# A change to a kernel

A Trainium2 kernel in Tile for eight cores. Each change is traced through the code before it is run; then its result is given, and at the end why.

## The inputs

From the reference program:

~~~python
D_MODEL = 1024
BATCH = 1
SEQ = 512
DEPTH = 1
GLA_HEADS = 4
GLA_QK = D_MODEL // 2
GLA_V = D_MODEL
GLA_DK = GLA_QK // GLA_HEADS
GLA_DV = GLA_V // GLA_HEADS
GLA_LOWRANK = 16
GLA_LOGIT_NORM = 16.0
HGRN_EXPAND = 128
HGRN_HEADS = D_MODEL // HGRN_EXPAND
HGRN_K = D_MODEL
HGRN_V = D_MODEL
HGRN_DV = HGRN_V // HGRN_HEADS
D_FF = ((8 * D_MODEL // 3 + 255) // 256) * 256
CONV_W = 3
CHUNK = 64
EPS = 1e-6
IN_SIZES = (GLA_QK, GLA_QK, GLA_V, GLA_V, GLA_LOWRANK,
            HGRN_K, HGRN_K, HGRN_V, HGRN_V, D_MODEL, D_MODEL)
D_IN = sum(IN_SIZES)
kernel_name = "hybrid_gla_hgrn2_convffn_adaln"
_drawn_inputs = setup_float32
def setup_float32(seed: int = 0) -> dict:
    key = jax.random.key(0)
    ks = jax.random.split(key, 20)
    def nrm(k, shape, scale):
        return jax.random.normal(k, shape, jnp.float32) * scale
    return {
        "x": nrm(ks[0], (BATCH, SEQ, D_MODEL), 1.0),
        "c": nrm(ks[1], (BATCH, D_MODEL), 1.0),
        "w_ada": nrm(ks[2], (DEPTH, D_MODEL, 6 * D_MODEL), 0.5 * D_MODEL ** -0.5),
        "b_ada": nrm(ks[3], (DEPTH, 6 * D_MODEL), 0.02),
        "norm_mix_w": 1.0 + nrm(ks[4], (DEPTH, D_MODEL), 0.02),
        "w_in": nrm(ks[5], (DEPTH, D_MODEL, D_IN), D_MODEL ** -0.5),
        "w_gk2": nrm(ks[6], (DEPTH, GLA_LOWRANK, GLA_QK), GLA_LOWRANK ** -0.5),
        "b_gk2": nrm(ks[7], (DEPTH, GLA_QK), 0.1),
        "gla_norm_w": 1.0 + nrm(ks[8], (DEPTH, GLA_DV), 0.02),
        "hgrn_lb": nrm(ks[9], (DEPTH + 1, HGRN_K), 0.1),
        "hgrn_norm_w": 1.0 + nrm(ks[10], (DEPTH, HGRN_DV), 0.02),
        "w_out": nrm(ks[11], (DEPTH, D_MODEL, D_MODEL), D_MODEL ** -0.5),
        "norm_ffn_w": 1.0 + nrm(ks[12], (DEPTH, D_MODEL), 0.02),
        "w_up": nrm(ks[13], (DEPTH, D_MODEL, 2 * D_FF), D_MODEL ** -0.5),
        "conv_w": nrm(ks[14], (DEPTH, CONV_W, 2 * D_FF), CONV_W ** -0.5),
        "conv_b": nrm(ks[15], (DEPTH, 2 * D_FF), 0.02),
        "w_down": nrm(ks[16], (DEPTH, D_FF, D_MODEL), D_FF ** -0.5),
        "final_norm_w": 1.0 + nrm(ks[17], (D_MODEL,), 0.02),
    }
def setup_float32(seed=0):
    import zlib
    import numpy as np
    out = dict(_drawn_inputs(seed))
    spreads = {}
    factors = {'b_ada': 2.736,
     'norm_mix_w': 8.0,
     'w_gk2': 2.728,
     'b_gk2': 8.0,
     'gla_norm_w': 27.145,
     'hgrn_lb': 8.0,
     'hgrn_norm_w': 22.985,
     'norm_ffn_w': 22.748,
     'conv_b': 21.99,
     'final_norm_w': 8.503}
    for name, (base, spread) in spreads.items():
        noise = np.random.default_rng([zlib.crc32(name.encode()), seed]).standard_normal(out[name].shape)
        drawn = base * np.exp(spread * noise) if base else spread * noise
        out[name] = __import__('jax').numpy.asarray(drawn.astype(out[name].dtype))
    for name, factor in factors.items():
        out[name] = (out[name] * factor).astype(out[name].dtype)
    return out
def setup_inputs():
    return {k: jnp.asarray(v).astype(jnp.bfloat16) for k, v in setup_float32(0).items()}
~~~

## The kernel

This version passes the check below.

~~~python
import numpy as np
import ml_dtypes
from concourse import mybir
import concourse.bass as bass
from concourse.alu_op_type import AluOpType as OP
BF = mybir.dt.bfloat16
F32 = mybir.dt.float32
ACT = mybir.ActivationFunctionType
AX = mybir.AxisListType
R8 = ("core_a", "core_b", "hbm")
R4 = ("core_a", "core_b")
EPS = 1e-6
OFF = dict(gq=0, gk=512, gv=1024, gg=2048, glr=3072, hq=3088, hf=4112, hi=5136, hg=6160, ma=7184, mb=8208)
def input_shard_spec():
    return {
        "c": (None, R8),
        "w_ada": (None, R8, None),
        "w_gk2": (None, None, R4),
        "b_gk2": (None, R4),
        "gla_norm_w": (None, "hbm"),
        "hgrn_lb": (None, R8),
    }
def kernel(tc, ins, outs):
    nc = tc.nc
    v, s, g, te = nc.vector, nc.scalar, nc.gpsimd, nc.tensor
    out = outs[0]
    NH, TN = 2, 256
    PC = ((0, 0, 32), (1, 0, 16), (1, 16, 16))
    pid = nc.sync.partition_id()
    ident_np = np.eye(128, dtype=np.float32).astype(ml_dtypes.bfloat16)
    pp_ = np.arange(128)[:, None] % 64
    mask_np = np.tile((np.arange(64)[None, :] >= pp_).astype(np.int16), (1, 4))
    sel_np = (np.arange(8)[:, None] // 2 == np.arange(8)[None, :] // 2).astype(np.float32) / 2
    ident_d = nc.inline_tensor(ident_np, name="c_ident")
    mask_d = nc.inline_tensor(mask_np, name="c_mask")
    sel_d = nc.inline_tensor(sel_np, name="c_sel")
    JM = ((0, 128), (1, 128), (2, 96))
    with tc.sbuf_pool(name="sb", bufs=1) as sb, tc.sbuf_pool(name="wk", bufs=1) as wk, \
            tc.psum_pool(name="ps", bufs=1) as ps, tc.manual_schedule(engines={
                mybir.EngineType.Activation, mybir.EngineType.SP, mybir.EngineType.DVE, mybir.EngineType.Pool, mybir.EngineType.PE}):
        def pj(name, shape=(128, 512), dt=F32):
            return ps.tile(list(shape), dt, name=name, tag="pj", bufs=3)
        def la(name, shape=(128, 512), dt=F32):
            return ps.tile(list(shape), dt, name=name, tag="la", bufs=2)
        def tl(name, shape, dt=F32, **kw):
            return sb.tile(list(shape), dt, name=name, **kw)
        def wt(name, shape, dt=F32, **kw):
            return wk.tile(list(shape), dt, name=name, **kw)
        c_sb = tl("c_sb", (128, 1), BF)
        c_act = tl("c_act", (128, 1), BF)
        wada = tl("wada", (128, 6144), BF, tag="wd")
        x_sb = tl("x_sb", (128, 4, 1024), BF, tag="xw")
        xo = tl("xo", (64, 1024), BF)
        xoT = tl("xoT", (128, 8, 64))
        hT = tl("hT", (128, 8, 512), BF)
        rowsA = tl("rowsA", (56, 128), BF)
        rowsB = tl("rowsB", (19, 128), BF)
        gt0 = tl("gt0", (1, 8))
        gt1 = tl("gt1", (1, 8))
        vec = tl("vec", (128, 80))
        cvr = tl("cvr", (8, 384), BF)
        cvv = tl("cvv", (128, 3, 8))
        ident = tl("ident", (128, 128), BF)
        mask = tl("mask", (128, 4, 64), mybir.dt.int16)
        rst = tl("rst", (128, 512))
        sel = tl("sel", (128, 8))
        wrow = tl("wrow", (128, 256), BF)
        one1024 = tl("one1024", (128, 128), BF)
        epsc = tl("epsc", (128, 1))
        wglr = tl("wglr", (128, 8, 32), BF)
        wgk0 = tl("wgk0", (16, 128), BF)
        wgs = tl("wgs", (128, 128), BF)
        whh = tl("whh", (128, 8, 2, 128), BF)
        wqk = tl("wqk", (128, 8, 2, 128), BF)
        wv = tl("wv", (128, 8, 2, 128), BF)
        wg = tl("wg", (128, 8, 4, 128), BF)
        wout = tl("wout", (128, 8, 1024), BF)
        wup = tl("wup", (128, 8, 2, 352), BF)
        adap = tl("adap", (128, 48))
        adag0 = tl("adag0", (128, 8, 16))
        adag1 = tl("adag1", (128, 8, 32))
        ada = tl("ada", (128, 48))
        ss = [tl(f"ss{h}", (128, 2)) for h in range(NH)]
        sx = [tl(f"sx{h}", (128, 2, 2)) for h in range(NH)]
        ssg = [tl(f"ssg{h}", (128, 8, 2)) for h in range(NH)]
        merged = [tl(f"merged{h}", (128, 8, 32), BF) for h in range(NH)]
        mg = [tl(f"mg{h}", (128, 8, 32), BF) for h in range(NH)]
        h2 = [[tl(f"h2{h}{i}", (128, 4, 32), BF) for i in range(2)] for h in range(NH)]
        H2 = [[tl(f"H2{h}{i}", (128, 8, 4, 32), BF) for i in range(2)] for h in range(NH)]
        hres = [tl(f"hres{h}", (128, 8, 32)) for h in range(NH)]
        hrs = [tl(f"hrs{h}", (128, 2, 8, 32), BF) for h in range(NH)]
        act = [[tl(f"act{p}{j}", (128, 8 * PC[p][2]), BF) for j in range(3)] for p in range(3)]
        pd = [[tl(f"pd{p}{q}", (128, 8, 4, PC[p][2]), BF) for q in range(2)] for p in range(3)]
        rv = [[tl(f"rv{p}{q}", (128, 8, 4, PC[p][2]), BF) for q in range(2)] for p in range(3)]
        fin = [tl(f"fin{h}", (128, 256), BF) for h in range(NH)]
        fin = [fin[0][:], fin[1][0:64], fin[1][64:128]]
        allt = [tl(f"allf{h}", (128, 8, 256), BF) for h in range(NH)]
        allf = [allt[0][:], allt[1][0:64], allt[1][64:128]]
        fmod = tl("fmod", (128, 8))
        gfb = tl("gfb", (128, 8), BF)
        identf = tl("identf", (128, 128))
        gfr = tl("gfr", (128, 1024), BF)
        shared = [adag0, adag1] + ssg + mg + H2[0] + H2[1] + rv[0] + rv[1] + rv[2] + allt
        with tc.collective(replica_groups=[list(range(8))], shared_outs=[t[:] for t in shared], sems=len(shared) + 4) as cc:
            semi = iter(cc.sems)
            def xchg(dst, src, **kw):
                sm = next(semi)
                n = cc.remote_dma_broadcast_einops(dst, src, remote_sem=sm, **kw)
                cc.wait_inc(sm, n, acquire=[dst])
            D = nc.sync.dma_start
            GD = nc.gpsimd.dma_start
            gate_i = [0]
            def gate(dep):
                i = gate_i[0]
                gate_i[0] += 1
                D(out=gt1[0:1, i:i + 1], in_=dep)
            D(out=c_sb[:], in_=ins["c"].rearrange("o p -> p o"))
            D(out=wada[:, 0:2048], in_=ins["w_ada"][0, :, 0:2048])
            D(out=rowsA[0:48, :], in_=ins["b_ada"][0].rearrange("(k p) -> k p", p=128))
            D(out=rowsA[48:56, :], in_=ins["norm_mix_w"][0].rearrange("(k p) -> k p", p=128))
            xr = ins["x"][0].rearrange("(a p) d -> p a d", p=128)
            for a in range(4):
                D(out=x_sb[:, a, :], in_=xr[:, a, :])
            W = ins["w_in"][0].rearrange("(k p) c -> p k c", p=128)
            GD(out=ident[:], in_=ident_d[:])
            g.memset(wglr[:], 0.0)
            GD(out=wgk0[:], in_=ins["w_gk2"][0])
            zz = tl("zz", (128, 128), BF)
            epsr = tl("epsr", (1, 128))
            oner = tl("oner", (1, 32))
            nhalf = tl("nhalf", (128, 1))
            g.memset(nhalf[:], -0.5)
            v.memset(epsr[:], EPS)
            v.memset(oner[:], 1.0)
            v.memset(cvr[:], 0.0)
            v.memset(zz[:], 0.0)
            v.memset(one1024[:], 1.0 / 1024)
            g.tensor_copy(identf[:], ident[:])
            v.memset(epsc[:], EPS)
            v.memset(wgs[:], 0.0)
            def warm(dep, n):
                pw = ps.tile([128, 512], F32, name="pw", tag="u", bufs=1)
                for _ in range(n):
                    te.matmul(pw[:], zz[:, 0:128], dep, start=True, stop=True)
            s.activation(c_act[:], c_sb[:], ACT.Silu)
            s.preload_act_table_set("natural_log_exp_and_others")
            rs = tl("rs", (128, 2, 4))
            lnx = tl("lnx", (128, 4))
            rstd = tl("rstd", (128, 4))
            pa = la("pa", (128, 16))
            for i in range(16):
                te.matmul(pa[:, i:i + 1], wada[:, i * 128:i * 128 + 128], c_act[:], start=True, stop=True)
            v.tensor_copy(adap[:, 0:16], pa[:])
            sm0 = next(semi)
            n0 = cc.remote_dma_broadcast_einops(adag0[:], adap[:, 0:16], remote_sem=sm0, repeat="R p f -> S p R f")
            g.tensor_copy(gt0[0:1, 0:1], adap[0:1, 0:1])
            GD(out=wglr[:, :, 0:16], in_=W[:, :, OFF["glr"]:OFF["glr"] + 16])
            gate(gt0[0:1, 0:1])
            cc.wait_inc(sm0, n0, acquire=[adag0[:]])
            pv = la("pv", (128, 80), BF)
            te.transpose(pv[:, 0:56], rowsA[:], ident[0:56, 0:56])
            dg = tl("dg", (128, 4, 128), BF)
            amod = tl("amod", (128, 8))
            PT = ("o", "la", "pj", "o", "la", "o", "la", "pj")
            pts = {}
            def x_sq(a):
                junk = wt("junk", (128, 1024), BF, tag="bd", bufs=2)
                s.activation(junk[:, 0:512], x_sb[:, a, 0:512], ACT.Square, accum_out=rs[:, 0, a:a + 1])
                v.scalar_tensor_tensor(junk[:, 512:1024], x_sb[:, a, 512:1024], 1.0, x_sb[:, a, 512:1024], op0=OP.mult, op1=OP.mult,
                                       accum_out=rs[:, 1, a:a + 1])
                v.tensor_tensor(rs[:, 0, a:a + 1], rs[:, 0, a:a + 1], rs[:, 1, a:a + 1], op=OP.add)
                if a < 3:
                    warm(x_sb[:, a, 0:512], 2)
            def x_rstd(a, n=1):
                s.activation(lnx[:, a:a + n], rs[:, 0, a:a + n], ACT.Ln, bias=epsc[:], scale=1.0 / 1024)
                s.activation(rstd[:, a:a + n], lnx[:, a:a + n], ACT.Exp, scale=-0.5)
            def x_dg(a):
                v.tensor_scalar(dg[:, a, :], ident[:], rstd[:, a:a + 1], None, op0=OP.mult)
            def x_pt(k, a):
                if k not in pts:
                    pts[k] = ps.tile([128, 512], F32, name="pt", tag=PT[k], bufs=dict(o=2, la=2, pj=3)[PT[k]])
                te.matmul(pts[k][:, a * 128:a * 128 + 128], x_sb[:, a, k * 128:k * 128 + 128], dg[:, a, :], start=True, stop=True)
            def x_ev(k):
                if k % 2 == 0:
                    v.tensor_scalar(hT[:, k, :], pts[k][:], amod[:, k:k + 1], ada[:, k:k + 1], op0=OP.mult, op1=OP.add)
                else:
                    s.activation(hT[:, k, :], pts[k][:], ACT.Identity, bias=ada[:, k:k + 1], scale=amod[:, k:k + 1])
            x_sq(0)
            x_sq(1)
            v.tensor_copy(vec[:, 0:56], pv[:, 0:56])
            x_rstd(0)
            x_sq(2)
            x_dg(0)
            x_sq(3)
            x_rstd(1, 2)
            x_rstd(3)
            x_dg(1)
            x_dg(2)
            v.tensor_reduce(ada[:, 0:16], adag0[:].rearrange("p r f -> p f r"), axis=AX.X, op=OP.add)
            v.tensor_tensor(ada[:, 0:16], ada[:, 0:16], vec[:, 0:16], op=OP.add)
            x_dg(3)
            v.scalar_tensor_tensor(amod[:], ada[:, 8:16], 1.0, vec[:, 48:56], op0=OP.add, op1=OP.mult)
            g.memset(rst[:], 1.0)
            g.memset(rst[:].rearrange("p (n u) -> p n u", u=64)[:, :, 0], 0.0)
            KK = [wt(f"KK{h}", (128, 2, 4, 128), BF) for h in range(NH)]
            scm = [wt(f"scm{h}", (128, 4, 128), BF) for h in range(NH)]
            for h in range(NH):
                g.memset(KK[h][:, :, :, 32:64], 0.0)
                g.memset(scm[h][:], 0.0)
            phf = pj("phf")
            phq = pj("phq")
            def hk(k, w, dst):
                te.matmul(dst[:], whh[:, k, w, :], hT[:, k, :], start=k == 0, stop=k == 7)
            for a in range(4):
                for k in range(5):
                    x_pt(k, a)
            warm(x_sb[:, 3, 0:512], 1)
            head = (pid // 2) * 128
            own = pid * 128
            cof = pid * 352
            def wl(dst, n, off):
                D(out=dst, in_=W[:, :, bass.ds(OFF[n] + off, 128)])
            wl(whh[:, :, 1, :], "hf", own)
            wl(whh[:, :, 0, :], "hq", own)
            D(out=rowsB[0:1, :], in_=ins["b_gk2"][:, :])
            D(out=rowsB[1:3, :], in_=ins["hgrn_lb"][:, :])
            D(out=rowsB[3:11, :], in_=ins["norm_ffn_w"][0].rearrange("(k p) -> k p", p=128))
            D(out=rowsB[11:19, :], in_=ins["final_norm_w"].rearrange("(k p) -> k p", p=128))
            wl(wqk[:, :, 1, :], "gk", head)
            wl(wqk[:, :, 0, :], "gq", head)
            wl(wv[:, :, 0, :], "gv", own)
            wl(wv[:, :, 1, :], "hi", own)
            for i, n in enumerate(("gg", "hg", "ma", "mb")):
                wl(wg[:, :, i, :], n, own)
            D(out=mask[:].rearrange("p a c -> p (a c)"), in_=mask_d[:])
            D(out=sel[:], in_=sel_d[bass.ds(pid, 1), :].broadcast_to([128, 8]))
            D(out=wrow[:, 0:128], in_=ins["gla_norm_w"][:, :].broadcast_to([128, 128]))
            D(out=wrow[:, 128:256], in_=ins["hgrn_norm_w"][:, :].broadcast_to([128, 128]))
            for a in range(2):
                D(out=wada[:, 2048 + a * 2048:4096 + a * 2048], in_=ins["w_ada"][0, :, 2048 + a * 2048:4096 + a * 2048])
            wdn = tl("wdn", (128, 4, 1024), BF, tag="xw")
            D(out=cvr[0:6, 0:352], in_=ins["conv_w"][0].rearrange("s (g c) -> (s g) c", g=2)[:, bass.ds(cof, 352)])
            D(out=cvr[6:8, 0:352], in_=ins["conv_b"][0].rearrange("(g c) -> g c", g=2)[:, bass.ds(cof, 352)])
            D(out=xo[0:32, :], in_=ins["x"][0, bass.ds(pid * 32, 32), :])
            for a in range(2):
                D(out=xo[32 + a * 16:48 + a * 16, :], in_=ins["x"][0, bass.ds(pid * 16 + 256 + a * 128, 16), :])
            wor = ins["w_out"][0].rearrange("(k p) d -> p k d", p=128)
            for k in range(0, 8, 2):
                D(out=wout[:, k:k + 2, :], in_=wor[:, k:k + 2, :])
            wur = ins["w_up"][0].rearrange("(k p) (g c) -> p k g c", p=128, g=2)
            def load_wup(k0, k1):
                for k in range(k0, k1, 2):
                    for gi in range(2):
                        D(out=wup[:, k:k + 2, gi, :], in_=wur[:, k:k + 2, gi, bass.ds(cof, 352)])
            load_wup(0, 2)
            for k in range(5):
                x_ev(k)
            for k in range(8):
                hk(k, 1, phf)
                if k < 3:
                    for a in range(4):
                        x_pt(k + 5, a)
                    x_ev(k + 5)
            s.preload_act_table_set("silu_and_others")
            pvb = la("pvb", (128, 20), BF)
            te.transpose(pvb[:, 0:19], rowsB[:], ident[0:19, 0:19])
            pg = la("pg")
            for k in range(8):
                jj = k % 4
                te.matmul(pg[32 * jj:32 * jj + 32, :], wglr[:, k, :], hT[:, k, :], start=k < 4, stop=k >= 4, tile_position=(0, 32 * jj))
            for k in range(8):
                hk(k, 0, phq)
            v.tensor_copy(vec[:, 72:75], pvb[:, 0:3])
            v.tensor_copy(vec[:, 56:72], pvb[:, 3:19])
            lbt = tl("lbt", (128, 6))
            v.tensor_tensor(lbt[:, 0:1], vec[:, 73:74], vec[:, 74:75], op=OP.subtract)
            s.activation(lbt[:, 1:2], lbt[:, 0:1], ACT.Tanh, scale=0.5)
            v.tensor_scalar(lbt[:, 2:3], lbt[:, 1:2], -0.25, 0.25, op0=OP.mult, op1=OP.add)
            v.tensor_scalar(lbt[:, 3:4], lbt[:, 1:2], 0.25, 0.75, op0=OP.mult, op1=OP.add)
            v.tensor_scalar(lbt[:, 4:5], lbt[:, 1:2], 0.25, -0.25, op0=OP.mult, op1=OP.add)
            bgk = tl("bgk", (128, 1))
            v.tensor_scalar(bgk[:], vec[:, 72:73], 1.0 / 16, None, op0=OP.mult)
            for j in range(4):
                v.tensor_scalar(wgs[32 * j:32 * j + 16, :], wgk0[:], 1.0 / 16, None, op0=OP.mult)
            def proj(dst, w):
                for k in range(8):
                    te.matmul(dst, w[:, k, :], hT[:, k, :], start=k == 0, stop=k == 7)
            glr = wt("glr", (128, 512), BF)
            pk = la("pk")
            th = wt("th", (128, 512))
            qs = wt("qs", (128, 512), BF)
            ab = wt("ab", (128, 512))
            mn = wt("mn", (128, 512))
            key = wt("key", (128, 512), BF)
            s.activation(th[:], phf[:], ACT.Tanh, scale=0.5)
            s.activation(qs[:], phq[:], ACT.Silu)
            s.preload_act_table_set("natural_log_exp_and_others")
            LG = wt("LG", (128, 2, 512))
            b = wt("b", (128, 2, 512))
            s.activation(LG[:, 1, :], th[:], ACT.Ln, bias=lbt[:, 3:4], scale=lbt[:, 2:3])
            v.tensor_copy(glr[:], pg[:])
            te.matmul(pk[:], wgs[:], glr[:], start=True, stop=True)
            v.tensor_scalar(key[:], th[:], lbt[:, 4:5], lbt[:, 2:3], op0=OP.mult, op1=OP.add)
            v.tensor_scalar(mn[:], pk[:], bgk[:], 0.0, op0=OP.add, op1=OP.min)
            s.activation(ab[:], pk[:], ACT.Abs, bias=bgk[:])
            s.activation(ab[:], ab[:], ACT.Exp, scale=-16.0)
            s.activation(ab[:], ab[:], ACT.Ln, bias=1.0)
            v.tensor_tensor_scan(b[:, 1, :], rst[:], LG[:, 1, :], 0.0, op0=OP.mult, op1=OP.add)
            vv = wt("vv", (128, 4, 256), BF)
            pvs = []
            def vvcp(a2):
                s.activation(vv[:, a2 * 2:a2 * 2 + 2, :], pvs[a2][:], ACT.Copy)
            pgk = ps.tile([128, 512], F32, name="pgk", tag="o", bufs=2)
            proj(pgk[:], wqk[:, :, 1, :])
            pgq = ps.tile([128, 512], F32, name="pgq", tag="o", bufs=2)
            proj(pgq[:], wqk[:, :, 0, :])
            for a2 in range(2):
                pvv = pj("pvv", (128, 2, 256))
                for a in range(2):
                    t0 = (a2 * 2 + a) * 128
                    for k in range(8):
                        te.matmul(pvv[:, a, :], hT[:, k, t0:t0 + 128], wv[:, k].rearrange("p g c -> p (g c)"), start=k == 0, stop=k == 7)
                pvs.append(pvv)
            e1 = wt("e1", (128, 2, 512), BF)
            e2 = wt("e2", (128, 2, 512), BF)
            qq = [wt(f"qq{h}", (128, 2, TN), BF) for h in range(NH)]
            kkf = [wt(f"kkf{h}", (128, 2, TN), BF) for h in range(NH)]
            qe = [wt(f"qe{h}", (128, 2, TN), BF) for h in range(NH)]
            kd = [wt(f"kd{h}", (128, 2, TN), BF) for h in range(NH)]
            ex = wt("ex", (128, 2, 48))
            sc_ = 128.0 ** -0.5
            def decay(hd):
                bh = b[:, hd, :]
                b4 = bh.rearrange("p (n u) -> p n u", u=32)
                bc = bh.rearrange("p (n u) -> p n u", u=64)
                bd = wt("bd", (128, 16, 32), bufs=2)
                v.tensor_tensor(bd[:], b4, b4[:, :, 15:16].broadcast_to([128, 16, 32]), op=OP.subtract)
                sm = wt("sm", (128, 48), bufs=2)
                g.tensor_copy(sm[:, 0:16], b4[:, :, 15])
                g.tensor_tensor(sm[:, 16:32].rearrange("p (n u) -> p n u", u=2),
                                bc[:, :, 63:64].broadcast_to([128, 8, 2]), bc[:, :, 15:48:32], op=OP.subtract)
                g.tensor_tensor(sm[:, 32:40], bc[:, :, 47], bc[:, :, 15], op=OP.subtract)
                g.tensor_copy(sm[:, 40:48], bc[:, :, 63])
                bdf = bd[:].rearrange("p n u -> p (n u)")
                s.activation(e2[:, hd, :], bdf, ACT.Exp, scale=-1.0)
                s.activation(e1[:, hd, :], bdf, ACT.Exp)
                s.activation(ex[:, hd, :], sm[:], ACT.Exp)
            def scaled_a(hd, h):
                cs = slice(h * TN, h * TN + TN)
                kh, qh, K = kkf[h][:, hd, :], qq[h][:, hd, :], KK[h]
                v.tensor_tensor(kh, (key if hd else pgk)[:, cs], e2[:, hd, cs], op=OP.mult)
                kk4 = kh.rearrange("p (n u) -> p n u", u=64)
                g.tensor_copy(K[:, hd, :, 0:32], kk4[:, :, 0:32])
                g.tensor_copy(K[:, hd, :, 96:128], kk4[:, :, 32:64])
                v.scalar_tensor_tensor(qh, (qs if hd else pgq)[:, cs], sc_, e1[:, hd, cs], op0=OP.mult, op1=OP.mult)
            def scaled_b(hd, h):
                exh = ex[:, hd, :]
                kh, qh, K = kkf[h][:, hd, :], qq[h][:, hd, :], KK[h]
                kk4 = kh.rearrange("p (n u) -> p n u", u=64)
                v.tensor_tensor(K[:, hd, :, 64:96], kk4[:, :, 0:32], exh[:, 32 + 4 * h:36 + 4 * h].unsqueeze(2).broadcast_to([128, 4, 32]), op=OP.mult)
                v.tensor_tensor(kd[h][:, hd, :].rearrange("p (n u) -> p n u", u=32), kh.rearrange("p (n u) -> p n u", u=32),
                                exh[:, 16 + 8 * h:24 + 8 * h].unsqueeze(2).broadcast_to([128, 8, 32]), op=OP.mult)
                (g if h else v).tensor_tensor(qe[h][:, hd, :].rearrange("p (n u) -> p n u", u=32), qh.rearrange("p (n u) -> p n u", u=32),
                                exh[:, 8 * h:8 * h + 8].unsqueeze(2).broadcast_to([128, 8, 32]), op=OP.mult)
            def scaled(hd, h):
                scaled_a(hd, h)
                scaled_b(hd, h)
            decay(1)
            g.tensor_scalar(wrow[:], wrow[:], 0.5, None, op0=OP.mult)
            vvcp(0)
            v.scalar_tensor_tensor(LG[:, 0, :], ab[:], -1.0 / 16, mn[:], op0=OP.mult, op1=OP.add)
            v.tensor_tensor_scan(b[:, 0, :], rst[:], LG[:, 0, :], 0.0, op0=OP.mult, op1=OP.add)
            decay(0)
            vvcp(1)
            s.preload_act_table_set("silu_and_others")
            scaled(1, 0)
            scaled(0, 0)
            def ada2_send():
                pb = la("pb", (128, 32))
                for i in range(32):
                    te.matmul(pb[:, i:i + 1], wada[:, 2048 + i * 128:2048 + i * 128 + 128], c_act[:], start=True, stop=True)
                v.tensor_copy(adap[:, 16:48], pb[:])
                xchg(adag1[:], adap[:, 16:48], repeat="R p f -> S p R f")
            S = {}
            G = [wt(f"G{h}", (128, 2, 256), BF) for h in range(NH)]
            def attn_a(h):
                pkt = la("pkt", (128, 2, 2, 128), BF)
                kdT = wt("kdT", (128, 2, 2, 128), BF, bufs=2)
                for hd in (1, 0):
                    for a in range(2):
                        te.transpose(pkt[:, hd, a, :], kd[h][:, hd, a * 128:a * 128 + 128], ident[:])
                psc = la("psc", (128, 2, 2, 64))
                for hd in (1, 0):
                    for c in range(4):
                        q0 = 64 * (c % 2)
                        te.matmul(psc[q0:q0 + 64, hd, c // 2, 0:32], KK[h][:, hd, c, 0:64], qq[h][:, hd, c * 64:c * 64 + 32], start=True, stop=True)
                        te.matmul(psc[q0:q0 + 64, hd, c // 2, 32:64], KK[h][:, hd, c, 64:128], qq[h][:, hd, c * 64 + 32:c * 64 + 64], start=True, stop=True)
                s.activation(kdT[:], pkt[:], ACT.Copy)
                sch = scm[h]
                for q0 in (0, 64):
                    v.copy_predicated(sch[q0:q0 + 64, :, q0:q0 + 64], mask[q0:q0 + 64], psc[q0:q0 + 64].rearrange("p a b c -> p (a b) c"))
                return kdT
            def attn_b(h, kdT, fill):
                sch = scm[h]
                oT = ps.tile([128, 2, 2, 128], F32, name="oT", tag="o", bufs=2)
                oTs[h] = oT
                U = [ps.tile([128, 4, 128], F32, name="U", tag="u", bufs=1), la("U1", (128, 4, 128))]
                for c in range(4):
                    for hd in (1, 0):
                        q0, ga = 64 * (c % 2), h * 2 + c // 2
                        te.matmul(U[c % 2][:, hd * 2 + c // 2, :], kdT[q0:q0 + 64, hd, c // 2, :], vv[q0:q0 + 64, ga, hd * 128:hd * 128 + 128], start=True, stop=True)
                for c in range(4):
                    for hd in (1, 0):
                        q0, gc, a = 64 * (c % 2), h * 4 + c, c // 2
                        prev = S.get((hd, gc))
                        dst = oT[q0:q0 + 64, a, hd, :]
                        te.matmul(dst, sch[:, hd * 2 + a, q0:q0 + 64], vv[:, h * 2 + a, hd * 128:hd * 128 + 128], start=True, stop=prev is None)
                        if prev is not None:
                            te.matmul(dst, qe[h][:, hd, c * 64:c * 64 + 64], prev[:], start=False, stop=True)
                        if gc < 7:
                            nx = tl(f"S{hd}{gc + 1}", (128, 128), BF)
                            u_ = U[c % 2][:, hd * 2 + a, :]
                            if prev is None:
                                s.activation(nx[:], u_, ACT.Copy)
                            else:
                                v.scalar_tensor_tensor(nx[:], prev[:], ex[:, hd, 40 + gc:41 + gc], u_, op0=OP.mult, op1=OP.add)
                            S[(hd, gc + 1)] = nx
                            yield
                    fill()
            sgs = {}
            def gates_mm(a):
                pgt = pj("pgt")
                sgs[a] = [pgt]
                for k in range(8):
                    te.matmul(pgt[:], hT[:, k, a * 128:a * 128 + 128], wg[:, k].rearrange("p g c -> p (g c)"), start=k == 0, stop=k == 7)
                    yield
            def gates_act(a):
                pgt = sgs[a][0]
                sg = wt("sg", (128, 256), BF, bufs=4)
                tm = wt("tm", (128, 256), BF, bufs=4)
                s.activation(sg[:], pgt[:, 0:256], ACT.Silu)
                s.activation(tm[:], pgt[:, 256:512], ACT.Tanh, scale=0.5)
                g.tensor_tensor(sg[:], sg[:], wrow[:], op=OP.mult)
                sgs[a] = [sg, tm]
            def gates_g(a):
                sg, tm = sgs[a]
                v.scalar_tensor_tensor(G[a // 2][:, a % 2, :], tm[:], 1.0, sg[:], op0=OP.add, op1=OP.mult)
            def run(*gens):
                gens = list(gens)
                while gens:
                    for q in list(gens):
                        try:
                            next(q)
                        except StopIteration:
                            gens.remove(q)
            def filler(gen, n):
                def f():
                    for _ in range(n):
                        next(gen, None)
                return f
            def stats(h, oT):
                for hd in (0, 1):
                    for a in range(2):
                        jq = wt("jq", (128, 128), BF, bufs=2)
                        s.activation(jq[:], oT[:, a, hd, :], ACT.Square, accum_out=sx[h][:, 1, a:a + 1] if hd else ss[h][:, a:a + 1])
                xchg(ssg[h][:], ss[h][:], repeat="R p f -> S p R f")
            def merge(h, oT):
                s8 = wt("s8", (128, 8, 2), bufs=2)
                rr = wt("rr", (128, 2, 2), bufs=2)
                v.tensor_tensor(s8[:], ssg[h][:], sel[:].unsqueeze(2).broadcast_to([128, 8, 2]), op=OP.mult)
                yield
                v.tensor_reduce(sx[h][:, 0, :], s8[:].rearrange("p r f -> p f r"), axis=AX.X, op=OP.add)
                if h == 0:
                    v.tensor_scalar(sx[h][:], sx[h][:], 1.0 / 128, EPS, op0=OP.mult, op1=OP.add)
                    g.tensor_tensor(rr[:], sx[h][:], nhalf[:].unsqueeze(2).broadcast_to([128, 2, 2]), op=OP.pow)
                else:
                    s.activation(rr[:], sx[h][:], ACT.Ln, bias=epsc[:], scale=1.0 / 128)
                    s.activation(rr[:], rr[:], ACT.Exp, scale=-0.5)
                yield
                pm = la("pm", (128, 2, 128), BF)
                m1 = [wt("m1", (128, 128), BF, bufs=2) for _ in range(2)]
                m2 = [wt("m2", (128, 128), BF, bufs=2) for _ in range(2)]
                for a in range(2):
                    v.scalar_tensor_tensor(m2[a][:], oT[:, a, 1, :], rr[:, 1, a:a + 1], G[h][:, a, 128:256], op0=OP.mult, op1=OP.mult)
                    yield
                    v.scalar_tensor_tensor(m1[a][:], oT[:, a, 0, :], rr[:, 0, a:a + 1], G[h][:, a, 0:128], op0=OP.mult, op1=OP.mult)
                    yield
                for a in range(2):
                    v.tensor_tensor(m1[a][:], m1[a][:], m2[a][:], op=OP.add)
                    te.transpose(pm[:, a, :], m1[a][:], ident[:])
                yield
                if h == 0:
                    v.tensor_copy(merged[h][:].rearrange("p r t -> p (r t)"), pm[:].rearrange("p a t -> p (a t)"))
                else:
                    v.tensor_copy(merged[h][:].rearrange("p r (a t) -> p r a t", a=2), pm[:].rearrange("p a (r t) -> p r a t", r=8))
                xchg(mg[h][:], merged[h][:], rearrange="R p S t -> S p R t")
                yield
            def bc8(ap, n):
                return ap.unsqueeze(2).broadcast_to([128, 8, n])
            def ada2_recv():
                v.tensor_reduce(ada[:, 16:48], adag1[:].rearrange("p r f -> p f r"), axis=AX.X, op=OP.add)
                v.tensor_tensor(ada[:, 16:48], ada[:, 16:48], vec[:, 16:48], op=OP.add)
                v.tensor_copy(gfb[:], ada[:, 40:48])
                v.scalar_tensor_tensor(fmod[:], ada[:, 32:40], 1.0, vec[:, 56:64], op0=OP.add, op1=OP.mult)
            def xo_conv():
                px = la("px", (128, 8, 64), BF)
                for k in range(8):
                    te.transpose(px[:, k, :], xo[:, k * 128:k * 128 + 128], ident[0:64, 0:64])
                s.activation(xoT[:], px[:], ACT.Copy)
                pc = la("pc", (128, 3, 8), BF)
                for j in range(3):
                    te.transpose(pc[:, j, :], cvr[:, j * 128:j * 128 + 128], ident[0:8, 0:8])
                s.activation(cvv[:], pc[:], ACT.Copy)
            pys = {}
            def post_mm(h):
                py = la("py", (128, 8, 32))
                pys[h] = py
                for j in range(8):
                    for r in range(8):
                        te.matmul(py[:, j, :], wout[:, r, j * 128:j * 128 + 128], mg[h][:, r, :], start=r == 0, stop=r == 7)
            def post(h, fill=lambda: None):
                py = pys[h]
                hr = hres[h][:]
                tmp = wt("tmp", (128, 8, 32), tag="y", bufs=2)
                v.tensor_tensor(tmp[:], py[:], bc8(ada[:, 16:24], 32), op=OP.mult)
                yield
                v.tensor_tensor(hr, tmp[:], xoT[:, :, h * 32:h * 32 + 32], op=OP.add)
                yield
                sq2 = wt("sq2", (128, 8, 32), BF, tag="sq3", bufs=2)
                s.activation(sq2[:], hr, ACT.Square)
                pq = la("pq", (128, 32))
                for j in range(8):
                    te.matmul(pq[:], one1024[:], sq2[:, j, :], start=j == 0, stop=j == 7)
                yield
                hA = wt("hA", (128, 8, 32), bufs=2)
                v.tensor_tensor(hA[:], hr, bc8(fmod[:], 32), op=OP.mult)
                fill()
                r2 = wt("r2", (128, 32), bufs=2)
                s.activation(r2[:], pq[:], ACT.Ln, bias=epsc[:])
                s.activation(r2[:], r2[:], ACT.Exp, scale=-0.5)
                for i in (0, 4):
                    v.tensor_tensor(hA[:, i:i + 4], hA[:, i:i + 4], r2[:].unsqueeze(1).broadcast_to([128, 4, 32]), op=OP.mult)
                yield
                for i in (0, 1):
                    v.tensor_tensor(h2[h][i][:], hA[:, 4 * i:4 * i + 4], ada[:, 24 + 4 * i:28 + 4 * i].unsqueeze(2).broadcast_to([128, 4, 32]), op=OP.add)
                    xchg(H2[h][i][:].rearrange("p r k t -> p r (k t)"), h2[h][i][:].rearrange("p k t -> p (k t)"), repeat="R p f -> S p R f")
                yield
            ub = {}
            pus, cah = {}, {}
            PEC = {(p, j): ((), (0,), ((), (0,), (0, 1))[j])[p] for p in range(3) for j in range(3)}
            def cw(j, gi, si):
                return cvv[0:JM[j][1], j, si * 2 + gi:si * 2 + gi + 1]
            dgws = []
            def diag_w(n, pool=False):
                if not dgws:
                    dgws.append(tl("dgw", (128, 18, 128), BF, tag="wd"))
                    dgws.append(iter(range(18)))
                for _ in range(n):
                    i = next(dgws[1])
                    j, gi, si = i // 6, i // 3 % 2, i % 3
                    sc = cvv[:, j, si * 2 + gi:si * 2 + gi + 1]
                    if pool:
                        g.tensor_scalar(dgws[0][:, i, :], ident[:], sc, None, op0=OP.mult)
                    else:
                        s.activation(dgws[0][:, i, :], ident[:], ACT.Copy, scale=sc)
            def up(p, j, mid=lambda: None):
                m = JM[j][1]
                h, t0, tn = PC[p]
                pu = pus[(p, j)] = pj("pu", (128, 2, 8 * tn))
                for i in range(2):
                    for gi in range(2):
                        for k in range(4 * i, 4 * i + 4):
                            te.matmul(pu[0:m, gi, :], wup[:, k, gi, j * 128:j * 128 + m], H2[h][i][:, :, k % 4, t0:t0 + tn],
                                      start=k == 0 and gi == 0, stop=k == 7 and gi == 1)
                        if (i, gi) == (1, 0):
                            mid()
            def conv(p, j, hook=lambda: None, fill=lambda: None):
                m, n = JM[j][1], 8 * PC[p][2]
                pu = pus[(p, j)]
                u = ub[(p, j)] = tl(f"ub{p}{j}", (128, 2, n + 2), BF)
                if p == 0:
                    g.memset(u[0:m, :, 0:2], 0.0)
                else:
                    pn = 8 * PC[p - 1][2]
                    g.tensor_copy(u[0:m, :, 0:2], ub[(p - 1, j)][0:m, :, pn:pn + 2])
                cas = cah[(p, j)] = [None if gi in PEC[(p, j)] else wt(f"ca{n}", (128, n), BF, bufs=4) for gi in range(2)]
                if 0 in PEC[(p, j)]:
                    s.activation(u[0:m, :, 2:n + 2], pu[0:m], ACT.Copy)
                else:
                    s.activation(u[0:m, 0, 2:n + 2], pu[0:m, 0, :], ACT.Copy)
                    s.activation(cas[0][0:m], pu[0:m, 0, :], ACT.Identity, bias=cw(j, 0, 3), scale=cw(j, 0, 2))
                    s.activation(u[0:m, 1, 2:n + 2], pu[0:m, 1, :], ACT.Copy)
                hook()
                if 1 not in PEC[(p, j)]:
                    g.tensor_scalar(cas[1][0:m], u[0:m, 1, 2:n + 2], cw(j, 1, 2), cw(j, 1, 3), op0=OP.mult, op1=OP.add)
                for gi in range(2):
                    if gi in PEC[(p, j)]:
                        continue
                    for si in (1, 0):
                        v.scalar_tensor_tensor(cas[gi][0:m], u[0:m, gi, si:si + n], cw(j, gi, si), cas[gi][0:m], op0=OP.mult, op1=OP.add)
                        fill()
            def conv_pe(p, j):
                m, n = JM[j][1], 8 * PC[p][2]
                for gi in PEC[(p, j)]:
                    for si in range(3):
                        te.matmul(pus[(p, j)][0:m, gi, :], dgws[0][0:m, j * 6 + gi * 3 + si, 0:m], ub[(p, j)][0:m, gi, si:si + n], start=si == 0, stop=si == 2)
            def ffn_act(p, j):
                m, n = JM[j][1], 8 * PC[p][2]
                sl = wt(f"sl{n}", (128, n), BF, bufs=2)
                pu, cas = pus[(p, j)], cah[(p, j)]
                if cas[0] is None:
                    s.activation(sl[0:m], pu[0:m, 0, :], ACT.Silu, bias=cw(j, 0, 3))
                else:
                    s.activation(sl[0:m], cas[0][0:m], ACT.Silu)
                if cas[1] is None:
                    v.scalar_tensor_tensor(act[p][j][0:m, :], pu[0:m, 1, :], cw(j, 1, 3), sl[0:m], op0=OP.add, op1=OP.mult)
                else:
                    v.tensor_tensor(act[p][j][0:m, :], sl[0:m], cas[1][0:m], op=OP.mult)
            pps = {}
            def down_mm(p, js):
                n = 8 * PC[p][2]
                ni = 512 // n
                if p not in pps:
                    pps[p] = [ps.tile([128, ni, n], F32, name="pp", tag=tg, bufs=nb)
                              for tg, nb in (("o", 2), ("o", 2), ("u", 1), ("pj", 3))[0:8 // ni]]
                for j in js:
                    m = JM[j][1]
                    for jd in range(8):
                        i = jd % ni
                        te.matmul(pps[p][jd // ni][:, i, :], wdn[0:m, j, jd * 128:jd * 128 + 128], act[p][j][0:m, :],
                                  start=j == 0 and i == 0, stop=j == 2 and i == ni - 1)
            def down_x(p):
                def send(q):
                    xchg(rv[p][q][:].rearrange("p r i t -> p r (i t)"), pd[p][q][:].rearrange("p r i t -> p r (i t)"),
                         rearrange="R p S f -> S p R f")
                if p:
                    for q in range(2):
                        src = pps[p][q][:].rearrange("p i (r t) -> p r i t", r=8)
                        if q and p == 2:
                            v.tensor_copy(pd[p][q][:], src)
                        else:
                            s.activation(pd[p][q][:], src, ACT.Copy)
                        send(q)
                    return
                for q in range(4):
                    dst = pd[p][q // 2][:, :, (q % 2) * 2:(q % 2) * 2 + 2, :]
                    src = pps[p][q][:].rearrange("p i (r t) -> p r i t", r=8)
                    if q % 2:
                        v.tensor_copy(dst, src)
                        send(q // 2)
                    else:
                        s.activation(dst, src, ACT.Copy)
            pdn = {}
            def after_send(i):
                g.memset(gt0[0:1, i:i + 1], 0.0)
                gate(gt0[0:1, i:i + 1])
            def load_wdn():
                D(out=wdn[:, 0:2, :], in_=ins["w_down"][0, bass.ds(cof, 256), :].rearrange("(j p) d -> p j d", p=128))
                D(out=wdn[0:96, 2, :], in_=ins["w_down"][0, bass.ds(cof + 256, 96), :])
            pgf = []
            def gf_mm():
                for q in range(2):
                    pgf.append(pj("pgf", (128, 512)))
                    for i in range(4):
                        te.matmul(pgf[q][:, i * 128:i * 128 + 128], gfb[:, q * 4 + i:q * 4 + i + 1].broadcast_to([128, 128]), ident[:], start=True, stop=True)
                        yield
            def gf_copy(q):
                s.activation(gfr[:, q * 512:q * 512 + 512], pgf[q][:], ACT.Copy)
            def gf_scale():
                for j, m in JM:
                    v.tensor_tensor(wdn[0:m, j, :], wdn[0:m, j, :], gfr[0:m, :], op=OP.mult)
                    yield
            def final_res(p):
                h, t0, tn = PC[p]
                py = pj("pdn", (128, 8, tn)) if p != 1 else ps.tile([128, 8, tn], F32, name="pdn", tag="u", bufs=1)
                pdn[p] = py
                for i in range(2):
                    te.matmul(py[:], ident[:], hrs[h][:, i, :, t0:t0 + tn], start=i == 0, stop=False)
            def res_split(h):
                g.tensor_copy(hrs[h][:, 0], hres[h][:])
                g.tensor_tensor(hrs[h][:, 1], hres[h][:], hrs[h][:, 0], op=OP.subtract)
            def final_mm(p):
                py = pdn[p]
                for q in range(2):
                    for r in range(8):
                        te.matmul(py[:, 4 * q:4 * q + 4, :], ident[:], rv[p][q][:, r, :, :], start=False, stop=q == 1 and r == 7)
            r3s = {}
            def final(p):
                h, t0, tn = PC[p]
                py = pdn[p]
                n = 4 * tn
                yb = wt(f"yb{tn}", (128, 2, tn, 4), BF, bufs=1)
                sq3 = wt(f"sq{tn}", (128, 8, tn), BF, tag="sq3" if tn == 32 else "sq16", bufs=2 if tn == 32 else 1)
                s.activation(sq3[:], py[:], ACT.Square)
                v.tensor_tensor(yb[:].rearrange("p i t q -> p q i t"), py[:].rearrange("p (q i) t -> p q i t", i=2),
                                vec[:, 64:72].rearrange("p (q i) -> p q i", i=2).unsqueeze(3).broadcast_to([128, 4, 2, tn]), op=OP.mult)
                yield
                pq = la("pq3", (n, tn))
                if p < 2:
                    te.matmul(pq[:], epsr[:, 0:n], oner[:, 0:tn], start=True, stop=False)
                for j in range(8):
                    te.matmul(pq[:], one1024[:, 0:n], sq3[:, j, :], start=p == 2 and j == 0, stop=j == 7)
                pf = la("pf", (n, 2, 128))
                for i in range(2):
                    te.matmul(pf[:, i, :], yb[:, i].rearrange("p t q -> p (t q)"), ident[:], start=True, stop=True)
                r3 = r3s[p] = wt("r3", (128, 2), bufs=2)
                jr = wt("jr", (128, 32), bufs=2)
                v.scalar_tensor_tensor(jr[0:n, 0:tn], pq[:], 1.0, tsel[0:n, 0:tn], op0=OP.mult, op1=OP.mult, accum_out=r3[0:n, 0:1])
                if p == 2:
                    s.activation(r3[0:n, 0:1], r3[0:n, 0:1], ACT.Ln, bias=epsc[0:n])
                    s.activation(r3[0:n, 1:2], r3[0:n, 0:1], ACT.Exp, scale=-0.5)
                else:
                    g.tensor_tensor(r3[0:n, 1:2], r3[0:n, 0:1], nhalf[0:n], op=OP.pow)
                yield
                v.tensor_scalar(fin[p], pf[:].rearrange("p i d -> p (i d)"), r3[0:n, 1:2], None, op0=OP.mult)
                yield
                for c in (0, 2 * tn):
                    xchg(allf[p][c:c + 2 * tn, :, :], fin[p][c:c + 2 * tn, :], repeat="R p f -> S p R f")
                row = (0, 256, 384)[p]
                for c, q in ((0, D), (2 * tn, nc.scalar.dma_start if p == 2 else D)):
                    if p == 0 and c:
                        yield
                    q(out=out[0, row:row + 8 * tn, :].rearrange("(r t) (q d) -> (t q) r d", r=8, q=4)[c:c + 2 * tn], in_=allf[p][c:c + 2 * tn, :, :])
                yield
            oTs = {}
            gen = {a: gates_mm(a) for a in range(4)}
            def gchain():
                for a in range(4):
                    yield from gen[a]
                    gates_act(a)
            gg = gchain()
            filler(gg, 5)()
            scaled_a(0, 1)
            kdT0 = attn_a(0)
            filler(gg, 3)()
            run(attn_b(0, kdT0, filler(gg, 2)))
            scaled(1, 1)
            scaled_b(0, 1)
            gates_g(0)
            stats(0, oTs[0])
            kdT1 = attn_a(1)
            filler(gg, 3)()
            ada2_send()
            after_send(1)
            load_wup(2, 8)
            b1 = attn_b(1, kdT1, filler(gg, 2))
            mr0 = merge(0, oTs[0])
            filler(b1, 5)()
            filler(mr0, 2)()
            run(b1)
            gates_g(1)
            filler(mr0, 5)()
            stats(1, oTs[1])
            filler(gg, 5)()
            run(mr0)
            run(gg)
            xo_conv()
            s.preload_act_table_set("natural_log_exp_and_others")
            after_send(2)
            load_wdn()
            ada2_recv()
            run(gf_mm())
            warm(hT[:, 0, :], 4)
            post_mm(0)
            gates_g(2)
            gates_g(3)
            mr1 = merge(1, oTs[1])
            filler(mr1, 6)()
            diag_w(5, True)
            p0 = post(0)
            next(p0)
            warm(hT[:, 0, :], 2)
            next(mr1)
            next(p0)
            run(mr1)
            diag_w(2, True)
            filler(p0, 2)()
            tsel = tl("tsel", (128, 32))
            run(p0)
            diag_w(6, True)
            gf_copy(0)
            gf_copy(1)
            diag_w(5)
            warm(hT[:, 0, :], 6)
            post_mm(1)
            v.tensor_reduce(tsel[:], identf[:].rearrange("p (t q) -> p t q", q=4), axis=AX.X, op=OP.add)
            gs = gf_scale()
            next(gs)
            p1 = post(1)
            filler(p1, 2)()
            up(0, 0, mid=lambda: next(p1))
            run(p1)
            run(gs)
            s.preload_act_table_set("silu_and_others")
            conv(0, 0)
            up(0, 1)
            conv(0, 1, lambda: ffn_act(0, 0))
            res_split(0)
            up(0, 2)
            conv(0, 2, lambda: ffn_act(0, 1))
            res_split(1)
            up(1, 0)
            down_mm(0, (0,))
            conv(1, 0)
            ffn_act(0, 2)
            up(1, 1)
            conv_pe(1, 0)
            down_mm(0, (1,))
            conv(1, 1, lambda: ffn_act(1, 0))
            up(1, 2)
            conv_pe(1, 1)
            down_mm(0, (2,))
            conv(1, 2, lambda: (ffn_act(1, 1), down_x(0)))
            up(2, 0)
            conv_pe(1, 2)
            conv(2, 0, lambda: ffn_act(1, 2))
            down_mm(1, (0, 1))
            final_res(0)
            final_mm(0)
            f0 = final(0)
            next(f0)
            up(2, 1)
            conv_pe(2, 0)
            filler(f0, 2)()
            conv(2, 1, lambda: ffn_act(2, 0))
            down_mm(1, (2,))
            down_x(1)
            next(f0)
            up(2, 2)
            conv_pe(2, 1)
            conv(2, 2, lambda: ffn_act(2, 1))
            final_res(1)
            down_mm(2, (0,))
            conv_pe(2, 2)
            ffn_act(2, 2)
            down_mm(2, (1,))
            final_res(2)
            final_mm(1)
            f1 = final(1)
            next(f1)
            down_mm(2, (2,))
            down_x(2)
            next(f1)
            gate(r3s[1][0:1, 0:1])
            run(f0)
            s.preload_act_table_set("natural_log_exp_and_others")
            run(f1)
            final_mm(2)
            run(final(2))
~~~

## The check

Each version is built for the chip and then run in the instruction-level simulator with its race detector on. The run must end, and the outputs must be finite and agree with the reference within bounds. A version can fail by a data race, a semaphore race, a deadlock, NaN or inf, wrong values, a read of memory that it has not written, or a refusal by the build. The simulator fills memory that was never written with NaN and refuses most reads of bytes that still belong to an earlier tile. Tile gives a tile its slot at its first write; tiles of one tag take their slots in the order in which the code first writes them, while other ready work may be reordered; a deadlock over slots is found when the kernel is built.

## Change 1, to the kernel above

~~~diff
--- before.py
+++ after.py
@@ -760,40 +760,40 @@
             load_wdn()
             ada2_recv()
             run(gf_mm())
-            warm(hT[:, 0, :], 4)
             post_mm(0)
             gates_g(2)
             gates_g(3)
             mr1 = merge(1, oTs[1])
-            filler(mr1, 6)()
-            diag_w(5, True)
+            filler(mr1, 2)()
+            diag_w(7, True)
             p0 = post(0)
             next(p0)
             warm(hT[:, 0, :], 2)
             next(mr1)
             next(p0)
-            run(mr1)
-            diag_w(2, True)
+            filler(mr1, 3)()
             filler(p0, 2)()
+            next(mr1)
             tsel = tl("tsel", (128, 32))
             run(p0)
+            run(mr1)
             diag_w(6, True)
             gf_copy(0)
             gf_copy(1)
             diag_w(5)
             warm(hT[:, 0, :], 6)
-            post_mm(1)
             v.tensor_reduce(tsel[:], identf[:].rearrange("p (t q) -> p t q", q=4), axis=AX.X, op=OP.add)
             gs = gf_scale()
             next(gs)
             p1 = post(1)
+            up(0, 0)
+            post_mm(1)
+            run(gs)
             filler(p1, 2)()
-            up(0, 0, mid=lambda: next(p1))
+            conv(0, 0)
+            up(0, 1, mid=lambda: next(p1))
             run(p1)
-            run(gs)
             s.preload_act_table_set("silu_and_others")
-            conv(0, 0)
-            up(0, 1)
             conv(0, 1, lambda: ffn_act(0, 0))
             res_split(0)
             up(0, 2)
~~~

### Trace

1. Hunk lines in order.
 - `warm(hT[:, 0, :], 4)` goes: four PE writes to a `pw` tile, tag `u`.
 - `filler(mr1, 6)` becomes 2; `diag_w(5, True)` becomes 7 and `diag_w(2, True)` goes: tile `dgw`.
 - `run(mr1)` is split into `filler(mr1, 3)`, `next(mr1)` after `filler(p0, 2)`, and `run(mr1)` after `run(p0)`: tags `la`, `m1`, `m2`, buffer `mg[1]`, the order of `next(semi)`.
 - `post_mm(1)` moves behind `up(0, 0)`, which loses its `mid`: tags `la`, `pj`.
 - `run(gs)` moves ahead of `filler(p1, 2)`; `conv(0, 0)` ahead of the Silu preload; `up(0, 1)` gains `mid=next(p1)`.

2. Generator counts. `merge` yields after s8 (1), rr (2), the four products (3 to 6), adds and transposes (7), and copy and xchg (8). The new calls make 2, then 3, then 4 to 6, then 7, then 8 and the end. `post` yields tmp, hr, pq, hA*r2, xchg. For p0 the calls give 1, 2, 3 and 4, then 5. For p1, `filler(p1, 2)` gives 1 and 2, `mid` gives 3 and `run` gives 4 and 5. In `up`, `mid()` fires only at `(i, gi) == (1, 0)`, so once. Nothing is skipped or run twice.

3. `diag_w` against `iter(range(18))`: 7 + 6 + 5 = 18, so no StopIteration and all 18 diagonals are written before `conv_pe(1, 0)`.

4. Does tag `la` (two slots) close a cycle? First writes are now py0, pq0, pm, py1, pq1; `pm` is called for at yield 3 but first written at yield 7, after pq0. pm needs py0 free: its reader is `tmp` at p0 yield 1, already earlier on DVE and dependent on nothing after. py1 needs pq0 free: its reader is the `r2` Ln, issued at p0 yield 4, ahead of `post_mm(1)` on PE. pq1 needs pm free: its reader is the DVE copy into `merged[1]`, issued by `run(mr1)`. Each releasing reader precedes the claimant in code, so no slot cycle forms.

5. Tag `pj` (three slots): pgf0, pgf1, pu00, then pu01 and pu02. pu01 wants pgf0, read by `gf_copy(0)` on ACT before `conv(0, 0)`. pu10 wants pu00, read by `conv(0, 0)`, still earlier. Removing `pw` only takes one user off `u`.

6. Can the engines or cores block each other? PE runs pq0, the pm transposes, warm, `up(0, 0)` (waits on H2[0]), `post_mm(1)` (waits on mg[1]), then up(0,1) with pq1 inside. H2[0] depends on every core's post(0), whose DVE and ACT work precedes its PE wait. mg[1] needs pm and the `merged[1]` copy; the pm transposes come before `up(0, 0)` on PE, and the copy is ahead of `filler(p1, 2)` on DVE. pq1 waits on Square, which stands on ACT behind `conv(0, 0)`, which needs only pu00, already complete in PE order. No ring closes.

7. Semaphores. The H2[0] exchanges now take their sems from `semi` before mg[1]. All cores run one program, so the pairing stays the same on each, and each sem still serves one exchange. The total is unchanged. Which queue carries the sends is not printed; the order is the same on all cores.

8. Does `conv(0, 0)` under `natural_log_exp_and_others` read a missing function? For p = 0, `PEC` is empty, so ACT runs Copy and Identity only. The Trainium skill on ScalarE table sets says cheap functions such as copy and identity are in every set. `ffn_act(0, 0)`, the Silu, runs in conv(0,1) after the preload, and p1's Ln and Exp run before it.

9. pq1 inside the open pu01 group: the Trainium skill on PSUM says `first_mm` clears bits in its own bank only. pu01 is (128, 2, 256) fp32, exactly one 2 KiB bank, and pq1 sits in an `la` bank, so the partial sum survives.

10. Data before reads. `up(0, 0)` reads H2[0] after its `wait_inc` with `acquire`; wup was loaded whole by `load_wup(2, 8)`. `run(gs)` reads gfr, written by both `gf_copy` calls, and wdn from `load_wdn`, before `down_mm`. `cvv` comes from `xo_conv`. `tsel` is written well before `final`. Tag `ca256` has four buffers: conv(0,0) and conv(0,1) fill them, and conv(0,2) claims its two after `ffn_act(0, 0)`, so it waits on earlier readers only. `tsel` and `m1`/`m2` see no new sharing.

11. Weighing: nothing found fails. The riskiest new access is `up(0, 0)` holding PE ahead of `post_mm(1)`; the line closing it is `run(p0)`, which sends H2[0] before either, with the pm transposes also earlier. The forecast is a pass, with residual doubt over the unprinted send queue.

Verdict before the run: it passes the check (chance of passing: 88 in 100).

### Result

The version passed the check.

## Why change 1 passed

A near version read memory that it had not written, or went out of bounds:

~~~text
concourse.bass_interp.WorkerFailure: Worker process crashed during simulation: 1 (exit code 1), 2 (exit code 1), 3 (exit code 1), 4 (exit code 1), 5 (exit code 1), 7 (exit code 1), 8 (exit code 1)
Worker 1 raised RuntimeError: Attempt to read data for sbuf tensor dgw_950 (id: 177) accessed memory that's potentially conflicting with
- wada_109 (line 46, id: 8)
(The other workers' errors are in this exception's `raised`, and on stderr.)
~~~

From that version to this one:

~~~diff
--- before.py
+++ after.py
@@ -766,5 +766,5 @@
             mr1 = merge(1, oTs[1])
             filler(mr1, 2)()
-            diag_w(5, True)
+            diag_w(7, True)
             p0 = post(0)
             next(p0)
~~~

The easiest place to break was the diagonal count. `dgw` holds 18 weights (`(128, 18, 128)`, tag `wd`), handed out by `iter(range(18))`, and takes the slot of `wada`, of the same tag. This version calls `diag_w(7, True)`, `diag_w(6, True)` and `diag_w(5)`: 7 + 6 + 5 = 18, all written before the first reader, `conv_pe(1, 0)`. The old code had 5 + 2 + 6 + 5 = 18; the change drops `diag_w(2, True)` and raises the first call to 7.

The near version kept `diag_w(5, True)`, giving 16, so indices 16 and 17 stayed unwritten. `conv_pe(2, 2)` uses `gi` 0 and 1 (`PEC` gives `(0, 1)` at p = 2, j = 2) and so reads `j * 6 + gi * 3 + si` from 12 to 17. Its message names `dgw_950` against `wada_109`: a read of bytes still held by the earlier tile. That the reader is `conv_pe(2, 2)` is likely; the message does not name it. The refusal rule comes from the check's text, the count from the code.

The reordering also holds: each `la` and `pj` slot's last reader precedes its next claimant, and `conv(0, 0)` before the Silu preload uses only Copy and Identity on ScalarE, which a skill page puts in every table set.

The trace in hindsight. The forecast was right. Step 3 decided the case: its sum 7 + 6 + 5 = 18 recounts correctly, and it is what the near version lacks.
Step 10 is false where it says wup "was loaded whole by `load_wup(2, 8)`": that call covers k = 2 to 7; k = 0 and 1 come from the earlier `load_wup(0, 2)`. Both precede `up(0, 0)`, so the conclusion stands.
Step 7 left the send queue open, as it is not printed. The pass settles for the simulator that the new order of H2[0] before mg[1] neither blocks nor races; it does not settle this for the chip (not run).

To carry over. When calls that fill a shared tile through an iterator are merged or dropped, add up the remaining counts and compare them with the highest index a later reader uses, here 17 in `dgw`, whose slot earlier held `wada`.
